# Issue order of the vector-engine recombination adds in the last stage of the FFN down projection

A Trainium2 kernel in Tile, reviewed for correctness before it was run.

## The reference

~~~python
import jax, jax.numpy as jnp
from jax import lax
import numpy as np
D_MODEL = 1024
BATCH = 1
SEQ = 512
DEPTH = 1
NORM_EPS = 1e-6
RWKV_HEAD = 64
RWKV_HEADS = D_MODEL // RWKV_HEAD
RWKV_DIM = RWKV_HEADS * RWKV_HEAD
DECAY_LORA = 64
ICLR_LORA = 64
GATE_LORA = 160
GN_EPS = 64e-5
RWKV_SPLIT = (RWKV_DIM, RWKV_DIM, RWKV_DIM, DECAY_LORA, ICLR_LORA, GATE_LORA)
RWKV_COLS = sum(RWKV_SPLIT)
NSA_HEAD = 64
NSA_HEADS = D_MODEL // NSA_HEAD
NSA_GROUPS = 4
NSA_HPG = NSA_HEADS // NSA_GROUPS
NSA_KV = NSA_GROUPS * NSA_HEAD
CMP_BLOCK = 32
CMP_STRIDE = 16
CMP_HIDDEN = 128
SLC_BLOCK = 64
N_SELECT = 16
WINDOW = 512
Q_BLOCK = 128
NSA_SPLIT = (NSA_HEADS * NSA_HEAD,) + (NSA_KV,) * 6 + (3 * NSA_HEADS,)
NSA_COLS = sum(NSA_SPLIT)
GATE_COLS = 2 * D_MODEL
IN_COLS = RWKV_COLS + NSA_COLS + GATE_COLS
D_FF = ((8 * D_MODEL // 3 + 255) // 256) * 256
CONV_W = 3
NEG_INF = -1e30
TINY = 1e-30
FORCE = 1e9
kernel_name = "hybrid_rwkv7_nsa_convffn"
def rms_norm(x, g):
    xf = x.astype(jnp.float32)
    y = xf * lax.rsqrt(jnp.mean(xf * xf, axis=-1, keepdims=True) + NORM_EPS)
    return (y * g.astype(jnp.float32)).astype(x.dtype)
def masked_softmax(s, mask, axis):
    s = jnp.where(mask, s, NEG_INF)
    e = jnp.where(mask, jnp.exp(s - jnp.max(s, axis=axis, keepdims=True)), 0.0)
    return e / jnp.maximum(jnp.sum(e, axis=axis, keepdims=True), TINY)
def alibi_slopes():
    h = jnp.arange(1, NSA_HEADS + 1, dtype=jnp.float32)
    return jnp.exp2(-8.0 * h / NSA_HEADS).reshape(NSA_GROUPS, NSA_HPG)
def split_cols(z, widths):
    return jnp.split(z, [int(c) for c in np.cumsum(widths)[:-1]], axis=-1)
def wkv7_scan(r, w, k, v, a, b):
    B, _, H, N = r.shape
    def step(state, inp):
        r_t, w_t, k_t, v_t, a_t, b_t = inp
        sa = jnp.einsum('bhvk,bhk->bhv', state, a_t)
        state = (state * w_t[:, :, None, :] + sa[..., None] * b_t[:, :, None, :]
                 + v_t[..., None] * k_t[:, :, None, :])
        return state, jnp.einsum('bhvk,bhk->bhv', state, r_t)
    tm = lambda t: jnp.moveaxis(t, 1, 0)
    state0 = jnp.zeros((B, H, N, N), jnp.float32)
    _, y = lax.scan(step, state0, (tm(r), tm(w), tm(k), tm(v), tm(a), tm(b)))
    return jnp.moveaxis(y, 0, 1)
def rwkv7_time_mix(z, mu, w0, w2, a0, a2, g2, k_k, k_a, r_k, ln_w, ln_b):
    B, S, _ = z.shape
    f32 = jnp.float32
    prev = jnp.pad(z, ((0, 0), (1, 0), (0, 0)))[:, :-1]
    z = z + (prev - z) * mu
    r, k, v, wd, ad, gd = split_cols(z, RWKV_SPLIT)
    w_log = -jax.nn.softplus(-(w0 + jnp.tanh(wd) @ w2)) - 0.5
    decay = jnp.exp(-jnp.exp(w_log.astype(f32)))
    a = jax.nn.sigmoid(a0 + ad @ a2)
    g = jax.nn.sigmoid(gd) @ g2
    heads = lambda t: t.reshape(B, S, RWKV_HEADS, RWKV_HEAD).astype(f32)
    kk = heads(k * k_k)
    kk = kk / jnp.maximum(jnp.sqrt(jnp.sum(kk * kk, axis=-1, keepdims=True)), 1e-12)
    k = k * (1.0 + (a - 1.0) * k_a)
    r_h, k_h, v_h, a_h = heads(r), heads(k), heads(v), heads(a)
    y = wkv7_scan(r_h, heads(decay), k_h, v_h, -kk, kk * a_h)
    mean = jnp.mean(y, axis=-1, keepdims=True)
    var = jnp.mean(jnp.square(y - mean), axis=-1, keepdims=True)
    y = ((y - mean) * lax.rsqrt(var + GN_EPS)).reshape(B, S, RWKV_DIM)
    y = y * ln_w.astype(f32) + ln_b.astype(f32)
    bonus = jnp.sum(r_h * k_h * r_k.astype(f32), axis=-1, keepdims=True) * v_h
    y = y + bonus.reshape(B, S, RWKV_DIM)
    return (y * g.astype(f32)).astype(z.dtype)
def nsa_attention(z, cmp_pos_k, cmp_w1_k, cmp_w2_k, cmp_pos_v, cmp_w1_v, cmp_w2_v):
    B, S, _ = z.shape
    f32 = jnp.float32
    G, HG, DH = NSA_GROUPS, NSA_HPG, NSA_HEAD
    q, kc, vc, ks, vs, kw, vw, gl = split_cols(z, NSA_SPLIT)
    q = (q.astype(f32) * DH ** -0.5).reshape(B, S, G, HG, DH).transpose(0, 2, 3, 1, 4)
    gates = jax.nn.sigmoid(gl.astype(f32)).reshape(B, S, G, HG, 3).transpose(0, 2, 3, 1, 4)
    kv = lambda t: t.astype(f32).reshape(B, S, G, DH).transpose(0, 2, 1, 3)
    n_cmp = (S - CMP_BLOCK) // CMP_STRIDE + 1
    cidx = np.arange(n_cmp)[:, None] * CMP_STRIDE + np.arange(CMP_BLOCK)[None, :]
    def compress(t, pos, w1, w2):
        blk = kv(t)[:, :, cidx] + pos.astype(f32)
        hid = jax.nn.gelu(blk.reshape(B, G, n_cmp, CMP_BLOCK * DH) @ w1.astype(f32))
        return hid @ w2.astype(f32)
    k_cmp = compress(kc, cmp_pos_k, cmp_w1_k, cmp_w2_k)
    v_cmp = compress(vc, cmp_pos_v, cmp_w1_v, cmp_w2_v)
    cmp_end = jnp.asarray(cidx[:, -1], jnp.int32)
    cmp_mid = jnp.asarray(cidx.mean(axis=1), jnp.float32)
    n_sel = S // SLC_BLOCK
    top = min(N_SELECT, n_sel)
    k_slc = kv(ks).reshape(B, G, n_sel, SLC_BLOCK, DH)
    v_slc = kv(vs).reshape(B, G, n_sel, SLC_BLOCK, DH)
    r1, r2 = SLC_BLOCK // CMP_STRIDE, CMP_BLOCK // CMP_STRIDE
    off = np.array([m - n for m in range(r1) for n in range(r2)])
    imap_np = np.arange(n_sel)[:, None] * r1 + off[None, :]
    imap_ok = jnp.asarray((imap_np >= 0) & (imap_np < n_cmp))
    imap = jnp.asarray(np.clip(imap_np, 0, n_cmp - 1), jnp.int32)
    bi = jnp.arange(B)[:, None, None, None]
    gi = jnp.arange(G)[None, :, None, None]
    k_win = jnp.pad(kv(kw), ((0, 0), (0, 0), (WINDOW, 0), (0, 0)))
    v_win = jnp.pad(kv(vw), ((0, 0), (0, 0), (WINDOW, 0), (0, 0)))
    slopes = alibi_slopes()[None, :, :, None, None]
    def block(i):
        t0 = i * Q_BLOCK
        qb = lax.dynamic_slice_in_dim(q, t0, Q_BLOCK, axis=3)
        gb = lax.dynamic_slice_in_dim(gates, t0, Q_BLOCK, axis=3)
        t = t0 + jnp.arange(Q_BLOCK, dtype=jnp.int32)
        tf = t.astype(f32)
        s_c = jnp.einsum('bghtd,bgnd->bghtn', qb, k_cmp) - slopes * (tf[:, None] - cmp_mid[None, :])
        p_c = masked_softmax(s_c, cmp_end[None, :] <= t[:, None], -1)
        o_c = jnp.einsum('bghtn,bgnd->bghtd', p_c, v_cmp)
        imp_c = jnp.sum(p_c, axis=2)
        imp = jnp.sum(jnp.where(imap_ok, imp_c[..., imap], 0.0), axis=-1)
        cur = (t // SLC_BLOCK)[:, None]
        jb = jnp.arange(n_sel, dtype=jnp.int32)[None, :]
        forced = (jb == 0) | (jb == cur) | (jb == cur - 1)
        score = jnp.where(jb <= cur, jnp.where(forced, FORCE, imp), NEG_INF)
        vals, idx = lax.top_k(score, top)
        kg = k_slc[bi, gi, idx]
        vg = v_slc[bi, gi, idx]
        pos = idx[..., None] * SLC_BLOCK + jnp.arange(SLC_BLOCK, dtype=jnp.int32)
        dist_s = t[:, None, None] - pos
        mask_s = ((vals > 0.5 * NEG_INF)[..., None] & (dist_s >= 0))[:, :, None]
        s_s = (jnp.einsum('bghtd,bgtnld->bghtnl', qb, kg)
               - slopes[..., None] * dist_s.astype(f32)[:, :, None])
        p_s = masked_softmax(s_s, mask_s, (-2, -1))
        o_s = jnp.einsum('bghtnl,bgtnld->bghtd', p_s, vg)
        kwb = lax.dynamic_slice_in_dim(k_win, t0, Q_BLOCK + WINDOW, axis=2)
        vwb = lax.dynamic_slice_in_dim(v_win, t0, Q_BLOCK + WINDOW, axis=2)
        spos = t0 - WINDOW + jnp.arange(Q_BLOCK + WINDOW, dtype=jnp.int32)
        dist_w = t[:, None] - spos[None, :]
        mask_w = (spos[None, :] >= 0) & (dist_w >= 0) & (dist_w < WINDOW)
        s_w = jnp.einsum('bghtd,bgsd->bghts', qb, kwb) - slopes * dist_w.astype(f32)
        p_w = masked_softmax(s_w, mask_w, -1)
        o_w = jnp.einsum('bghts,bgsd->bghtd', p_w, vwb)
        return gb[..., 0:1] * o_c + gb[..., 1:2] * o_s + gb[..., 2:3] * o_w
    out = lax.map(block, jnp.arange(S // Q_BLOCK, dtype=jnp.int32))
    out = out.transpose(1, 0, 4, 2, 3, 5).reshape(B, S, NSA_HEADS * DH)
    return out.astype(z.dtype)
def causal_dwconv(u, w, b):
    C = u.shape[-1]
    y = lax.conv_general_dilated(u, w[:, None, :].astype(u.dtype), window_strides=(1,),
                                 padding=[(CONV_W - 1, 0)],
                                 dimension_numbers=('NWC', 'WIO', 'NWC'),
                                 feature_group_count=C)
    return y + b
def setup_inputs(seed: int = 0) -> dict:
    key = jax.random.key(seed)
    ks = jax.random.split(key, 32)
    f32 = jnp.float32
    L = DEPTH
    nrm = lambda k, shape, scale: jax.random.normal(k, shape, f32) * scale
    gain = lambda k, n: 1.0 + 0.05 * jax.random.normal(k, (L, n), f32)
    return {
        "x": jax.random.normal(ks[0], (BATCH, SEQ, D_MODEL), f32),
        "norm_mix_pre": gain(ks[1], D_MODEL),
        "norm_mix_post": gain(ks[2], D_MODEL),
        "norm_ffn_pre": gain(ks[3], D_MODEL),
        "norm_ffn_post": gain(ks[4], D_MODEL),
        "w_in": nrm(ks[5], (L, D_MODEL, IN_COLS), D_MODEL ** -0.5),
        "rwkv_mu": jax.random.uniform(ks[6], (L, RWKV_COLS), f32),
        "rwkv_w0": jax.random.uniform(ks[7], (L, RWKV_DIM), f32, minval=-6.0, maxval=0.0),
        "rwkv_w2": nrm(ks[8], (L, DECAY_LORA, RWKV_DIM), DECAY_LORA ** -0.5),
        "rwkv_a0": nrm(ks[9], (L, RWKV_DIM), 0.1),
        "rwkv_a2": nrm(ks[10], (L, ICLR_LORA, RWKV_DIM), ICLR_LORA ** -0.5),
        "rwkv_g2": nrm(ks[11], (L, GATE_LORA, RWKV_DIM), GATE_LORA ** -0.5),
        "rwkv_k_k": 0.85 + nrm(ks[12], (L, RWKV_DIM), 0.05),
        "rwkv_k_a": 1.0 + nrm(ks[13], (L, RWKV_DIM), 0.05),
        "rwkv_r_k": nrm(ks[14], (L, RWKV_HEADS, RWKV_HEAD), 0.1),
        "rwkv_ln_w": gain(ks[15], RWKV_DIM),
        "rwkv_ln_b": nrm(ks[16], (L, RWKV_DIM), 0.02),
        "cmp_pos_k": nrm(ks[17], (L, CMP_BLOCK, NSA_HEAD), 0.1),
        "cmp_w1_k": nrm(ks[18], (L, CMP_BLOCK * NSA_HEAD, CMP_HIDDEN), (CMP_BLOCK * NSA_HEAD) ** -0.5),
        "cmp_w2_k": nrm(ks[19], (L, CMP_HIDDEN, NSA_HEAD), CMP_HIDDEN ** -0.5),
        "cmp_pos_v": nrm(ks[20], (L, CMP_BLOCK, NSA_HEAD), 0.1),
        "cmp_w1_v": nrm(ks[21], (L, CMP_BLOCK * NSA_HEAD, CMP_HIDDEN), (CMP_BLOCK * NSA_HEAD) ** -0.5),
        "cmp_w2_v": nrm(ks[22], (L, CMP_HIDDEN, NSA_HEAD), CMP_HIDDEN ** -0.5),
        "w_branch_rwkv": nrm(ks[23], (L, RWKV_DIM, D_MODEL), RWKV_DIM ** -0.5),
        "w_branch_nsa": nrm(ks[24], (L, NSA_HEADS * NSA_HEAD, D_MODEL), (NSA_HEADS * NSA_HEAD) ** -0.5),
        "w_out": nrm(ks[25], (L, D_MODEL, D_MODEL), D_MODEL ** -0.5),
        "ffn_up": nrm(ks[26], (L, D_MODEL, 2 * D_FF), D_MODEL ** -0.5),
        "ffn_conv_w": nrm(ks[27], (L, CONV_W, 2 * D_FF), CONV_W ** -0.5),
        "ffn_conv_b": nrm(ks[28], (L, 2 * D_FF), 0.02),
        "ffn_down": nrm(ks[29], (L, D_FF, D_MODEL), D_FF ** -0.5),
    }
def reference(x, norm_mix_pre, norm_mix_post, norm_ffn_pre, norm_ffn_post, w_in,
              rwkv_mu, rwkv_w0, rwkv_w2, rwkv_a0, rwkv_a2, rwkv_g2, rwkv_k_k, rwkv_k_a,
              rwkv_r_k, rwkv_ln_w, rwkv_ln_b,
              cmp_pos_k, cmp_w1_k, cmp_w2_k, cmp_pos_v, cmp_w1_v, cmp_w2_v,
              w_branch_rwkv, w_branch_nsa, w_out,
              ffn_up, ffn_conv_w, ffn_conv_b, ffn_down):
    for l in range(DEPTH):
        h = rms_norm(x, norm_mix_pre[l])
        z = h @ w_in[l]
        z_rwkv, z_nsa, z_gate = jnp.split(z, [RWKV_COLS, RWKV_COLS + NSA_COLS], axis=-1)
        o_a = rwkv7_time_mix(z_rwkv, rwkv_mu[l], rwkv_w0[l], rwkv_w2[l], rwkv_a0[l],
                             rwkv_a2[l], rwkv_g2[l], rwkv_k_k[l], rwkv_k_a[l],
                             rwkv_r_k[l], rwkv_ln_w[l], rwkv_ln_b[l])
        o_b = nsa_attention(z_nsa, cmp_pos_k[l], cmp_w1_k[l], cmp_w2_k[l],
                            cmp_pos_v[l], cmp_w1_v[l], cmp_w2_v[l])
        g_a, g_b = jnp.split(jax.nn.sigmoid(z_gate), 2, axis=-1)
        m = g_a * (o_a @ w_branch_rwkv[l]) + g_b * (o_b @ w_branch_nsa[l])
        x = x + rms_norm(m @ w_out[l], norm_mix_post[l])
        h = rms_norm(x, norm_ffn_pre[l])
        u = causal_dwconv(h @ ffn_up[l], ffn_conv_w[l], ffn_conv_b[l])
        u_gate, u_val = jnp.split(u, 2, axis=-1)
        x = x + rms_norm((jax.nn.silu(u_gate) * u_val) @ ffn_down[l], norm_ffn_post[l])
    return x
_drawn_inputs = setup_inputs
def setup_inputs(seed=0):
    import zlib
    import numpy as np
    out = dict(_drawn_inputs(seed))
    spreads = {}
    factors = {'rwkv_ln_b': 4.324, 'cmp_pos_k': 8.0, 'ffn_conv_b': 3.514}
    for name, (base, spread) in spreads.items():
        noise = np.random.default_rng([zlib.crc32(name.encode()), seed]).standard_normal(out[name].shape)
        drawn = base * np.exp(spread * noise) if base else spread * noise
        out[name] = __import__('jax').numpy.asarray(drawn.astype(out[name].dtype))
    for name, factor in factors.items():
        out[name] = (out[name] * factor).astype(out[name].dtype)
    return out
~~~

## The kernel before

This version passed the check below.

Parts that the change does not touch are left out, as marked.

~~~python
from contextlib import ExitStack
import itertools
import numpy as np
import concourse.bass as bass
import concourse.tile as tile
from concourse import mybir
from concourse._compat import with_exitstack
F32 = mybir.dt.float32
F32R = mybir.dt.float32r
AF = mybir.ActivationFunctionType
OP = mybir.AluOpType
AX = mybir.AxisListType
PSUM = bass.MemoryType.PSUM
DRAM = bass.MemoryType.DRAM
S = 512
D = 1024
KT = 8
KAPPA = float(np.exp(-0.5))
BIG = 3.0e38
NCMP = 31
V_GMIX, V_GFFN, V_MU, V_MUL, V_W0, V_A0, V_KK, V_KA, V_RK, V_LNW, V_LNB = 0, 8, 16, 40, 43, 51, 59, 67, 75, 83, 91
WB = 3
RAWB = 4
SEVEN = (10, 11, 12, 13, 14, 15, 16, 17, 18, 19, 20, 21)
SGRP = 2
UPOS = {j: i for i, j in enumerate(SEVEN + tuple(sorted(set(range(22)) - set(SEVEN))))}
RB = 4
KH, TL = 11, 4
DCH = tuple(slice(i, min(i + 2, KH)) for i in range(0, KH, 2))
TURN = ((), (0, 1, 2, 4, 6, 8), (0, 1, 3, 4, 6, 7), (3, 6, 9), (2, 5, 8), (), ())
TCH = (slice(0, 4), slice(4, 8), slice(8, 11))
WU = 2
NT = 6
NF = 2
BS, DT = 3, 4
WS = (1, 2, 3, 3)
GP = 4
PR, CR, IY, FR = 0.6, 0.5, 31, 0.5
ID, IE, RD, RR, NG0, NQ1, PX, FN = (27, 27), (51, 51), (67, 67), (1.05, 0.85), 8, 4, 3, 1.15
NW, NU, PA, SK = 13, 3, 0.25, 4
SGROUPS = tuple(SEVEN[i:i + SGRP] for i in range(0, len(SEVEN), SGRP))
GRP = (((0, 2), (1, 2)), ((0, 1), (0, 3)), ((0, 0),), ((1, 1), (1, 3)), ((1, 0),))
ONACT, FILL2 = (0, 2, 4, 6, 7, 8), (9, 9, 9, 6, 10, 10, 10, 10)
V_EPS, V_SEL, NV = 99, 101, 103
@with_exitstack
def hybrid_layer(ctx: ExitStack, tc: tile.TileContext, a, out, dbg=None, stop=None):
    nc = tc.nc
    te, ve, sc, po, sy = nc.tensor, nc.vector, nc.scalar, nc.gpsimd, nc.sync
    def pool(name, side="left", c=None):
        p = tc.tile_pool(name=name, bufs=1, side=side, reuse_waits="tile")
# ... lines 51 to 54 left out
    ps = ctx.enter_context(tc.tile_pool(name="ps", bufs=2, space=PSUM))
    wp = pool("wp", c=ctx)
    dr = ctx.enter_context(tc.tile_pool(name="dr", bufs=2, space=DRAM))
    def pj(name):
        return ps.tile([128, 512], F32, tag="pj", name=name, bufs=2)
    def px(name):
        return ps.tile([128, 512], F32, tag="px", name=name, bufs=2)
    def py(name):
        return ps.tile([128, 512], F32, tag="py", name=name, bufs=2)
    pzs = []
    def pz_pool():
        c = ExitStack()
        pzs.append((c, c.enter_context(tc.tile_pool(name=f"pz{len(pzs)}", bufs=2, space=PSUM))))
# ... lines 68 to 70 left out
    def pz(name):
        return pzs[-1][1].tile([128, 512], F32, tag="pz", name=name, bufs=2)
    def const(name, shape):
        t = con.tile(shape, F32, name=name)
# ... lines 75 to 82 left out
    hh = hp.tile([128, KT, S], F32R, name="hh")
    hl = hp.tile([128, KT, S], F32R, name="hl")
    rl = pool("rl", c=rtx)
    xp = pool("xp", c=(xctx := ExitStack()))
    xt = xp.tile([128, 4, D], F32, name="xt")
    g1r = xp.tile([1, D + 128], F32, name="g1r")
    zero = xp.tile([128, 512], F32, name="zero")
    junk = xp.tile([128, 1], F32, name="junk")
# ... lines 91 to 116 left out
    def behind(i):
        tc.add_manual_dep(i.ins, last[i.ins.engine].ins.name,
# ... lines 119 to 123 left out
    vd = con.tile([128, 80], F32, name="vd")
# ... lines 125 to 136 left out
    def split_to(src, hi, lo, name, n, eng=None, p=None, late=False, tag="raw", bufs=RAWB):
        raw = (p or wp).tile([128, n], F32, tag=tag, name=name + "r", bufs=bufs)
# ... lines 139 to 143 left out
    def split_w(src, name, late=False):
        hs, ls = [], []
        for i in range(2):
            hi = wp.tile([128, 512], F32R, tag="whi", name=f"{name}h{i}", bufs=WB)
            lw = wp.tile([128, 512], F32R, tag="wlo", name=f"{name}l{i}", bufs=WB)
# ... lines 149 to 155 left out
    def rstd_of(ss, n, name, p):
        st = p.tile([128, 2], F32, tag=name[:2] + "st", name=name, bufs=4)
# ... lines 158 to 160 left out
    def norm_x(xt, t, gb, name, p):
        ss = p.tile([128, 1], F32, tag=name + "ss", name=f"{name}ss{t}", bufs=4)
        xn = p.tile([128, D], F32, tag=name + "xn", name=f"{name}xn{t}", bufs=3 if p is xp else 2)
        if name == "n2":
            s3 = p.tile([128, 3], F32, tag=name + "s3", name=f"{name}s3{t}", bufs=4)
# ... lines 166 to 189 left out
    def bcast(p, i, name):
        g = p.tile([128, D], F32, name=name)
# ... lines 192 to 198 left out
    oad = dr.tile([8, 128, S], F32, name="oad", bufs=1)
    obd = dr.tile([8, 128, S], F32, name="obd", bufs=1)
    gtd = dr.tile([8, 2, 128, S], F32, name="gtd", bufs=1)
    bvd = dr.tile([8, 128, S], F32, name="bvd", bufs=1)
    qd = dr.tile([8, 2, 128, S], F32, name="qd", bufs=1)
    vd_ = dr.tile([4, 128, S], F32, name="vd_", bufs=1)
    fsum = [[dr.tile([len(x), 128, 512], F32, name=f"fs{i}{x[0]}", bufs=1) for i in range(4)] for x in SGROUPS]
# ... lines 206 to 220 left out
    t24d = dr.tile([KH, 128, S], F32, name="t24d", bufs=1)
    dsum = [[dr.tile([k.stop - k.start, 128, 512], F32, name=f"ds{i}{k.start}", bufs=1) for i in range(4)] for k in DCH]
# ... lines 223 to 231 left out
    gates = con.tile([128, 4, 48], F32, name="gates")
# ... lines 233 to 249 left out
    def lora_l(b):
        w = [[xp.tile([128, 512], F32R, name=f"b{b}{x}{i}") for i in range(2)] for x in "hl"]
        raw = [xp.tile([128, 512], F32, tag="raw", name=f"b{b}r{i}", bufs=6) for i in range(2)]
# ... lines 253 to 304 left out
    def rconst(name, shape, src=None):
        t = rl.tile(shape, F32, name=name)
# ... lines 307 to 318 left out
    onesr = rl.tile([128, 128], F32R, name="onesr")
    ltw = rl.tile([128, S], F32R, name="ltw")
    lta = rl.tile([128, S], F32R, name="lta")
    lg1h = rc.tile([128, S], F32R, name="lg1h")
    lg1l = rc.tile([128, S], F32R, name="lg1l")
    lg2 = rc.tile([96, S], F32R, name="lg2")
    z0 = xp.tile([128, S], F32, name="z0")
# ... lines 326 to 331 left out
    z1 = xp.tile([128, S], F32, name="z1")
# ... lines 333 to 338 left out
    glt = xp.tile([128, S], F32, name="glt")
    ve.tensor_copy(glt, p2)
    z2 = xp.tile([128, S], F32, name="z2")
# ... lines 342 to 353 left out
    onesb = wp.tile([128, 128], F32, tag="raw", name="onesb", bufs=RAWB)
# ... lines 355 to 358 left out
    kcs = con.tile([128, 4, 2, 32], F32R, name="kcs")
    vcc = con.tile([128, 4, 64], F32, name="vcc")
    KCs = []
    def cproj(kv):
        KC = cp.tile([128, 8, 130], F32, tag="KC", name=f"KC{kv}", bufs=2)
        KCs.append(KC)
        pos = cp.tile([64, 32], F32, tag="pos", name=f"pos{kv}", bufs=2)
# ... lines 366 to 369 left out
        for half in range(2):
            p = pj(f"kc{kv}{half}")
            yield from proj_steps((35 if kv == 0 else 37) + half, f"kc{kv}{half}", p)
            z = cp.tile([128, 2, 8, 32], F32, tag="z", name=f"zc{kv}{half}", bufs=2)
# ... lines 374 to 380 left out
    def compress(kv):
        w1 = cp.tile([128, 16, 128], F32, tag="w1", name=f"w1{kv}", bufs=2)
        sy.dma_start(w1, a["w1k" if kv == 0 else "w1v"])
        w2 = cp.tile([128, 64], F32, tag="w2", name=f"w2{kv}", bufs=2)
# ... lines 385 to 391 left out
        hb = cp.tile([128, 1], F32, tag="hb", name=f"hb{kv}", bufs=2)
        ve.tensor_copy(hb, ph[:, 0:1])
        u = cp.tile([128, 4, 32], F32, tag="hu", name=f"hu{kv}", bufs=2)
        w = cp.tile([128, 4, 32], F32, tag="hv", name=f"hv{kv}", bufs=2)
# ... lines 396 to 444 left out
    def gsteps(i, p_, tag="gt", bufs=2):
# ... lines 446 to 448 left out
        g = p_.tile([128, S], F32, tag=tag, name=f"gt{x}{o8}", bufs=bufs)
        evict(sc.activation(g, p, AF.Tanh, scale=0.5))
        sc.dma_start(gtd[o8, x], g)
    def plain_out(blk, name, dst, p_):
        p = pj(name)
        yield from proj_steps(blk, name, p)
        z = p_[0].tile([128, S], F32, tag=p_[1], name=name + "z", bufs=p_[2])
# ... lines 456 to 460 left out
    def inputs(p, o):
        K = o.K = rw.tile([128, S], F32, tag="K", name=f"K{p}", bufs=2)
# ... lines 463 to 467 left out
        R = o.R = rw.tile([128, S], F32, tag="R", name=f"R{p}", bufs=1)
# ... lines 469 to 474 left out
        VW = o.VW = rw.tile([128, 64 + S], F32, tag="V", name=f"V{p}", bufs=1)
# ... lines 476 to 479 left out
        o.lh = rw.tile([128, 256], F32R, tag="lh", name=f"lh{p}", bufs=1)
        o.ll = rw.tile([128, 256], F32R, tag="ll", name=f"ll{p}", bufs=1)
        split_to(a["lwa"][p], o.lh, o.ll, f"lw{p}", 256)
    def group_tiles(g):
        o = G[g]
        o.AR = [rG.tile([128, 2, S], F32, tag=f"AR{i}", name=f"AR{g}{i}") for i in range(GP)]
        o.GS = rG.tile([128, 1 + GP, 8, 2, 64], F32, tag="GS", name=f"GS{g}")
        o.BKT = [rG.tile([128, 8, 128], F32, tag=f"BKT{i}", name=f"BKT{g}{i}") for i in range(GP)]
        o.UV = rG.tile([128, 8, GP, 2, 64], F32, tag="UV", name=f"UV{g}")
        o.LV = rG.tile([128, GP, 8, 64], F32, tag="LV", name=f"LV{g}")
        o.TT = rG.tile([128, GP, 8, 64], F32, tag="TT", name=f"TT{g}")
        o.Dc = rG.tile([128, GP, 8], F32, tag="Dc", name=f"Dc{g}")
        for h in range(2):
            po.memset(o.TT[64 * h + 32:64 * h + 64, :, :, 0:32], 0.0)
    def prep(p, o, gr=None):
        K, R, VW, lh, ll = o.K, o.R, o.VW, o.lh, o.ll
        V = VW[:, 64:]
        kkc = vec[:, V_KK + p:V_KK + p + 1]
        Q = rw.tile([128, S], F32, tag="T", name=f"Q{p}", bufs=NT)
        Ql = rw.tile([128, S], F32R, tag="T", name=f"Ql{p}", bufs=NT)
        Qh = rw.tile([128, S], F32R, tag="T", name=f"Qh{p}", bufs=NT)
# ... lines 501 to 506 left out
        C = rw.tile([128, S], F32, tag="T", name=f"C{p}", bufs=NT)
        T = rw.tile([128, S], F32, tag="T", name=f"T{p}", bufs=NT)
        sc.activation(T, pw, AF.Tanh, scale=0.5, bias=hw0[:, p:p + 1])
        po.tensor_scalar(T, T, -0.5 * KAPPA, -0.5 * KAPPA, op0=OP.mult, op1=OP.add)
        ve.tensor_tensor_scan(C, rmask, T, 0.0, op0=OP.mult, op1=OP.add)
        pa = pz(f"pa{p}")
        te.matmul(pa, lh[:, 128:], lta, start=True, stop=False)
        te.matmul(pa, ll[:, 128:], lta, start=False, stop=True)
        sc.activation(pa, pa, AF.Tanh, scale=0.5, bias=ha0[:, p:p + 1])
        F = rw.tile([128, S], F32, tag="T", name=f"F{p}", bufs=NT)
        sc.activation(F, pa, AF.Identity, scale=hka[:, p:p + 1], bias=oka[:, p:p + 1])
        pb = pz(f"pb{p}")
        te.matmul(pb, onesr, Qh, start=True, stop=False)
# ... lines 520 to 522 left out
        EC = rw.tile([128, 8, 65], F32, tag="EC", name=f"EC{p}", bufs=1)
        EN = rw.tile([128, S], F32, tag="T", name=f"EN{p}", bufs=NT)
# ... lines 525 to 531 left out
        KB = rw.tile([128, 8, 2, 64], F32, tag="KB", name=f"KB{p}", bufs=1)
        A = rw.tile([128, S], F32, tag="T", name=f"A{p}", bufs=NT)
        ve.scalar_tensor_tensor(A, pa, 1.0, EN, op0=OP.add, op1=OP.mult)
        ve.scalar_tensor_tensor(A, K, kkc, A, op0=OP.mult, op1=OP.mult)
        ve.scalar_tensor_tensor(Q.rearrange(c8, t=64), K.rearrange(c8, t=64), kkc, EC[:, :, 0:64],
# ... lines 537 to 545 left out
        rbh = o.rbh = rw.tile([128, S], F32R, tag="T", name=f"rbh{p}", bufs=NT)
        sc.activation(rbh, F, AF.Copy)
        rbl = o.rbl = rw.tile([128, S], F32R, tag="T", name=f"rbl{p}", bufs=NT)
# ... lines 549 to 552 left out
    def couple(p, o, gr, i):
        R, VW, Q, EC, KB = o.R, o.VW, o.Q, o.EC, o.KB
        AR = gr.AR[i]
# ... lines 556 to 608 left out
        bv = rw.tile([128, S], F32, tag="T", name=f"bv{p}", bufs=NT)
# ... lines 610 to 613 left out
    def invert(gr, g):
        yield
        XL = rh_.tile([128, 2, 32, 32], F32, tag="XB", name=f"XL{g}", bufs=2)
        LU, XU = XL[:, 0], XL[:, 1]
        TM = rh_.tile([128, 256], F32, tag="TM", name=f"TM{g}", bufs=1)
# ... lines 619 to 626 left out
        XP = pz_pool().tile([128, 32, 32], F32, name=f"XP{g}", bufs=1)
# ... lines 628 to 639 left out
        x1 = gr.x1 = rh_.tile([128, 2, 32, 32], F32, tag="XB", name=f"x1{g}", bufs=2)
# ... lines 641 to 652 left out
        XT = LU.rearrange("p i u -> p u i")
# ... lines 654 to 659 left out
    def recur(gr, g):
        x1 = gr.x1
        TT = gr.TT
        XN = x1[:, 0].rearrange("p c u -> p u c")
# ... lines 664 to 711 left out
        YT = gr.YT = rh_.tile([128, 4, GP, 2, 64], F32, tag="XB", name=f"YT{g}", bufs=2)
# ... lines 713 to 735 left out
        st = gr.st = rh_.tile([128, 2, 4, 2 * GP], F32, tag="gst", name=f"gst{g}", bufs=1)
        sq = gr.sq = {}
        def stat1(a, keep):
            Y8 = YT[:, a].rearrange("p i h v -> p (i h) v")
            keep(ve.tensor_reduce(st[:, 0, a], Y8, axis=AX.X, op=OP.add))
            ve.tensor_scalar(st[:, 0, a], st[:, 0, a], 1.0 / 64, None, op0=OP.mult)
            po.tensor_tensor(Y8, Y8, st[:, 0, a, :, None].to_broadcast([128, 2 * GP, 64]), op=OP.subtract)
            sq[a] = rh_.tile([128, 2 * GP, 64], F32, tag="TB", name=f"SQ{g}{a}", bufs=1)
            sc.activation(sq[a], Y8, AF.Square)
        def stat2(a, keep):
            keep(ve.tensor_reduce(st[:, 1, a], sq[a], axis=AX.X, op=OP.add))
        def free(i):
            return i
        St = None
        for c in range(8):
            xw, xs = px(f"xw{g}{c}"), px(f"xs{g}{c}")
            if c:
# ... lines 753 to 758 left out
                W = rh_.tile([128, GP, 64], F32, tag="W", name=f"W{g}{c}", bufs=1)
# ... lines 760 to 762 left out
                if c < 7:
                    SD = rh_.tile([128, GP, 64], F32, tag="SD", name=f"SD{g}{c}", bufs=1)
                    po.tensor_tensor(SD, St, gr.Dc[:, :, c, None].to_broadcast([128, GP, 64]), op=OP.mult)
            else:
                W = gr.LV[:, :, 0, :]
# ... lines 768 to 778 left out
            if c < 7:
# ... lines 780 to 783 left out
                SN = rh_.tile([128, GP, 64], F32, tag="S", name=f"S{g}{c + 1}", bufs=2)
# ... lines 785 to 795 left out
    def finish(gr, g):
# ... lines 797 to 810 left out
        for i in range(GP):
# ... lines 812 to 815 left out
            gh = rh_.tile([128, 256], F32R, tag="gh", name=f"gh{p}", bufs=1)
            gl = rh_.tile([128, 128], F32R, tag="gl", name=f"gl{p}", bufs=1)
            raw = rh_.tile([128, 256], F32, tag="TM", name=f"g2{p}r", bufs=1)
# ... lines 819 to 826 left out
            bvl = rh_.tile([128, S], F32, tag=("bvl", "TB")[g == 0 and i % 2], name=f"bvl{p}", bufs=1)
# ... lines 828 to 833 left out
            y2 = bvl if g == 0 else rh_.tile([128, S], F32, tag="TB", name=f"y2{p}", bufs=1)
# ... lines 835 to 856 left out
    G = [P(), P()]
    for g in range(2):
        G[g].ld = dr.tile([2, GP, 8, 2, 32, 32], F32, tag="ld", name=f"ld{g}", bufs=2)
        G[g].l2 = dr.tile([GP, 8, 2, 32, 32], F32, tag="l2", name=f"l2{g}", bufs=2)
# ... lines 861 to 892 left out
    kst = [nk.tile([128, 2, 2, S], F32R, name=f"kst{g}") for g in range(2)]
    dist = nk.tile([128, S], F32, name="dist")
    sy.dma_start(dist, a["dist"])
    cdist = nk.tile([128, 4, 32], F32, name="cdist")
    sy.dma_start(cdist, a["cdist"])
    cmask = nk.tile([128, 4, 32], F32, name="cmask")
    sy.dma_start(cmask, a["cmask"])
    qs = {}
    def qload(p8):
        qs[p8] = []
        for e in range(2):
            q = nk.tile([128, S], F32R, tag="qs", name=f"qs{p8}{e}", bufs=4)
# ... lines 905 to 913 left out
    def ztile(name, dt=F32):
        return zp[0].tile([128, S], dt, tag=zp[1], name=name, bufs=zp[2])
# ... lines 916 to 951 left out
    vt = na.tile([128, 4, 512], F32, name="vt")
    kst += [na.tile([128, 2, 2, S], F32R, name=f"kst{g}") for g in (2, 3)]
    vcp = na.tile([128, 4, 2, 128], F32R, name="vcp")
# ... lines 955 to 974 left out
    def compressed(p8, o):
# ... lines 976 to 981 left out
        s = o.s = nw.tile([128, 8, 32], F32, tag="sc", name=f"sc{p8}", bufs=2)
        t8 = nw.tile([128, 2, 8], F32, tag="sct", name=f"sct{p8}", bufs=2)
# ... lines 984 to 1003 left out
    def score(p8, o):
# ... lines 1005 to 1008 left out
        for e in range(2):
            h = 2 * p8 + e
            rh.append(nw.tile([128, S], F32, tag="rh", name=f"rh{h}", bufs=4))
            po.tensor_scalar(rh[e], dist, float(2.0 ** (-8.0 * (h + 1) / 16)), 1.0, op0=OP.mult, op1=OP.mult)
            st.append(nw.tile([128, 4, 8], F32, tag="stt", name=f"stt{h}", bufs=4))
# ... lines 1014 to 1030 left out
        for e, qb in ((0, 3), (0, 2), (1, 3), (1, 2), (0, 1), (0, 0), (1, 1), (1, 0)):
# ... lines 1032 to 1048 left out
            for b in range(2):
                sb = nw.tile([128, n], F32, tag=f"p{qb}{b}", name=f"p{h}{qb}{b}", bufs=4 if qb else 3)
# ... lines 1051 to 1064 left out
    def values(p8, o):
# ... lines 1066 to 1068 left out
        def compressed_turned():
# ... lines 1070 to 1074 left out
            pct = nw.tile([128, S], F32R, tag="pct", name=f"pct{p8}", bufs=1)
# ... lines 1076 to 1078 left out
        def turned(k):
            m, parts = [], []
            for e in range(2):
# ... lines 1082 to 1090 left out
                m.append(nw.tile([128, S], F32, tag="PT", name=f"PT{p8}{e}{k}", bufs=6))
# ... lines 1092 to 1102 left out
        def end():
# ... lines 1104 to 1107 left out
            o8 = nw.tile([128, S], F32, tag="o8", name=f"o8{p8}", bufs=1)
# ... lines 1109 to 1134 left out
    def load_branch(x, src, sh, sl, last=None):
        for k in range(KT):
# ... lines 1137 to 1139 left out
            else:
                t = st_.tile([128, S], F32, tag="t", name=f"t{x}{k}", bufs=4)
# ... lines 1142 to 1144 left out
    def branch(x, o8, sh, sl):
        g = st_.tile([128, S], F32, tag="g", name=f"g{x}{o8}", bufs=2)
# ... lines 1147 to 1177 left out
    for p8 in range(8):
# ... lines 1179 to 1200 left out
        if p8 == PX - 1:
# ... lines 1202 to 1208 left out
            ms = [st_.tile([128, S], F32, name=f"ms{o8}") for o8 in range(8)]
# ... lines 1210 to 1215 left out
    mh = mp.tile([128, KT, S], F32R, name="mh")
    ml = mp.tile([128, KT, S], F32R, name="ml")
    wo_w = {}
    def wo_load(i, p=None):
        half, k = divmod(i, KT)
        q, kk = divmod(k, 2)
        if i < NW:
            hi, lo = (mp.tile([128, 512], F32R, name=f"wo{x}{i}") for x in "hl")
        else:
            hi, lo = (wp.tile([128, 512], F32R, tag=f"w{x}", name=f"wo{x}{i}", bufs=WB) for x in ("hi", "lo"))
        split_to(a["wo"][half, q][:, kk * 512:kk * 512 + 512], hi, lo, f"wok{i}", 512, ve if i < NW else po, p, late=i < NW)
        wo_w[half, k] = hi, lo
    with pool("bp", "left") as bp:
        spb = [bp.tile([128, KT, S], F32R, name=f"sp{y}") for y in range(2)]
# ... lines 1230 to 1247 left out
    cvec = fx.tile([128, 176], F32, name="cvec")
# ... lines 1249 to 1251 left out
    def stat(acc, res, t, gb, name, p):
        ss = p.tile([128, 3], F32, tag=name + "ss", name=f"{name}ss{t}", bufs=4)
        ve.tensor_tensor(res[:, t, :], acc, gb[:, 0:512], op=OP.mult)
        junk = p.tile([128, 512], F32, tag=name + "jk", name=f"{name}jk{t}", bufs=1)
        sc.activation(junk, acc, AF.Square, accum_out=ss[:, 0:1])
        return ss
    def post(acc, res, ss, gb, name, p, t, each, x2):
        junk = p.tile([128, 512], F32, tag=name + "jk", name=f"{name}jl{t}", bufs=1)
        sc.activation(junk, acc, AF.Square, accum_out=ss[:, 1:2])
        tm = p.tile([128, 512], F32, tag=name + "tm", name=f"{name}tm{t}", bufs=2)
# ... lines 1262 to 1269 left out
    x2 = op.tile([128, 4, D], F32, name="x2")
    x2d = dr.tile([4, 128, D], F32, name="x2d", bufs=1)
# ... lines 1272 to 1276 left out
    def wo_tok(t, banks):
        ss = op.tile([128, 3], F32, tag="p1ss", name=f"p1ss{t}", bufs=4)
        ag = []
        for half in range(2):
# ... lines 1281 to 1288 left out
            junk = op.tile([128, 512], F32, tag="p1jk", name=f"p1jk{t}{half}", bufs=1)
            sc.activation(junk, acc, AF.Square, accum_out=ss[:, half:half + 1])
            tm = op.tile([128, 512], F32, tag="p1tm", name=f"p1tm{t}{half}", bufs=4)
# ... lines 1292 to 1302 left out
    def first(b):
        hs, ls = [], []
        for i in range(2):
            hs.append(f4.tile([128, 512], F32R, name=f"u4h{b}{i}"))
            ls.append(f4.tile([128, 512], F32R, name=f"u4l{b}{i}"))
            split_to(a["up4"][b % 2, i, UPOS[b // 2]], hs[i], ls[i], f"u4{b}{i}", 512, (po, ve)[i])
        up4.append((hs, ls))
    def half_up(b, half):
# ... lines 1311 to 1336 left out
    with pool("ff") as ff:
        ah = ff.tile([128, 22, S], F32R, name="ah")
        al = ff.tile([128, 22, S], F32R, name="al")
# ... lines 1340 to 1343 left out
        forms = [[fu.tile([128, hf, 256], F32R, name=f"tf{i}{x}") for x in "hl"] for i in range(4)]
        def quarter(t, r, c):
            return t[:, r * hf:(r + 1) * hf, (lft, rgt)[c]]
        def token_forms():
            with pool("tr", "left") as tr_:
                raws = [{(r, n): tr_.tile([128, 2, 256], F32, tag=f"tr{r}{n}", name=f"tr{c}{r}{n}", bufs=1)
                         for r in range(2) for n in range(2)} for c in range(2)]
                def load(c, r, n):
                    ks = slice(2 * c, 2 * c + 2)
                    keep(ve.tensor_tensor(raws[c][r, n], quarter(h2h, r, n)[:, ks].bitcast(F32),
                                          quarter(h2l, r, n)[:, ks].bitcast(F32), op=OP.add))
                def diff(c, o, x, y):
                    keep(ve.tensor_tensor(raws[c][o], raws[c][x], raws[c][y], op=OP.subtract))
                def high(c, i, o):
                    keep(sc.activation(forms[i][0][:, 2 * c:2 * c + 2], raws[c][o], AF.Copy))
                def low(c, i, o):
                    keep(ve.tensor_tensor(forms[i][1][:, 2 * c:2 * c + 2], raws[c][o],
                                          forms[i][0][:, 2 * c:2 * c + 2].bitcast(F32), op=OP.subtract))
                for c in range(2):
# ... lines 1363 to 1383 left out
            yield
        keep = tc.keep_in_program_order
        ring = itertools.count()
        def form_w(src, name, eng):
            n = next(ring)
            p_, tags, b = (wp, ("raw", "whi", "wlo"), (RAWB, WB)) if n % 8 % 3 == 1 else (sw, ("sraw", "shi", "slo"), (4, 5))
            hi = p_.tile([128, 512], F32R, tag=tags[1], name=name + "h", bufs=b[1])
            lo = p_.tile([128, 512], F32R, tag=tags[2], name=name + "l", bufs=b[1])
# ... lines 1392 to 1403 left out
        def seven(j):
# ... lines 1405 to 1417 left out
            u2, u4 = (sw.tile([128, 256], F32, tag=f"u{i}", name=f"su{i}{j}", bufs=1) for i in (2, 4))
# ... lines 1419 to 1422 left out
            prod(v[:, rgt], forms[0])
            add(u4, v[:, rgt], u2)
            prod(t[:, rgt], forms[2])
            prod(g[:, lft], tok(1, 0), first=False)
            add(v[:, rgt], t[:, rgt], u4)
            prod(g[:, rgt], tok(1, 1))
            add(g[:, rgt], g[:, rgt], u4, OP.subtract)
            prod(t[:, rgt], forms[3], first=False)
            add(v[:, lft], t[:, rgt], u2)
# ... lines 1432 to 1434 left out
        for j in range(22):
# ... lines 1436 to 1444 left out
            for x in range(2):
# ... lines 1446 to 1459 left out
                u = fu.tile([128, S], F32, tag=f"u{x}", name=f"u{blk}", bufs=2)
# ... lines 1461 to 1470 left out
                sc.activation(us[0], us[0], AF.Silu)
                po.tensor_tensor(us[1], us[0], us[1], op=OP.mult)
                y = us[1]
            else:
                sc.activation(sv_[0], us[0], AF.Silu)
                y = sv_[1] if j >= KH else us[1]
                ve.tensor_tensor(y, us[1], sv_[0], op=OP.mult)
            if j < KH:
                (po if sv_ is None else ve).tensor_tensor(y[:, rgt], y[:, rgt], y[:, lft], op=OP.subtract)
            sc.activation(ah[:, j, :], y, AF.Copy)
            ve.tensor_tensor(al[:, j, :], y, ah[:, j, :].bitcast(F32), op=OP.subtract)
            if j >= KH:
                if j == KH:
                    t2ctx = ExitStack()
                    t2 = pool("t2", "left", t2ctx)
                else:
                    sy.dma_start(t24d[j - 1 - KH], t24)
                t24 = t2.tile([128, S], F32, tag="t24", name=f"t24{j}", bufs=2)
                ve.tensor_tensor(t24[:, lft], y[:, rgt], ah[:, j - KH, rgt].bitcast(F32), op=OP.subtract)
                po.tensor_tensor(t24[:, lft], t24[:, lft], al[:, j - KH, rgt].bitcast(F32), op=OP.subtract)
                ve.tensor_tensor(t24[:, rgt], y[:, lft], t24[:, lft], op=OP.subtract)
            if j == 1:
                f4ctx.close()
        po.dma_start(t24d[21 - KH], t24)
        t2ctx.close()
        sctx2.close()
        fuctx.close()
        with pool("ep") as ep:
            res2 = ep.tile([128, 4, 512], F32, name="res2")
            pa, u4 = ([ep.tile([128, 512], F32, name=f"{n}{i}") for i in range(2)] for n in ("pa", "uf"))
            t24 = ep.tile([128, KH, S], F32, name="t24")
            g3 = ep.tile([128, D], F32, name="gb4")
            s2, x2 = {}, {}
            def store(t, hs):
                sy.dma_start(out[t * 128:(t + 1) * 128, hs], x2[t][:, hs])
            def load_x2(n):
                x = ep.tile([128, 2, D], F32, tag="x2b", name=f"x2b{n}", bufs=1)
                for i in range(2):
                    t = 2 * n + i
                    x2[t] = x[:, i, :]
                    keep(sy.dma_start(x2[t], x2d[t]))
            def tok(y, r, n, k):
                return y[:, r * KH:r * KH + KH, n * 256:n * 256 + 256][:, k]
            def put(x, r, n, c):
                keep(sc.activation(tok(ah, r, n, c), x, AF.Copy))
                keep(ve.tensor_tensor(tok(al, r, n, c), x, tok(ah, r, n, c).bitcast(F32), op=OP.subtract))
            def turn():
                for c in TCH:
                    keep(sy.dma_start(t24[:, c], t24d[c].rearrange("k p f -> p k f")))
                    yield
                for c in TCH:
                    x = ep.tile([128, 4, 256], F32, tag="tt", name=f"tt{c.start}", bufs=2)[:, :c.stop - c.start]
                    keep(ve.tensor_tensor(x, tok(ah, 0, 0, c).bitcast(F32), t24[:, c, lft], op=OP.subtract))
                    yield
                    keep(ve.tensor_tensor(x, x, tok(al, 0, 0, c).bitcast(F32), op=OP.add))
                    yield
                    put(x, 0, 0, c)
                    yield
                for c in TCH:
                    put(t24[:, c, lft], 0, 1, c)
                    yield
                for c in TCH:
                    put(t24[:, c, rgt], 1, 0, c)
                    yield
            turned = turn()
            ring = itertools.count()
            def down_w(f, k):
                n = next(ring)
                src = a["down4"][f[0], f[1], k] if isinstance(f, tuple) else dsum[k // 2][f][k % 2]
                if n < WB:
                    hi, lo = (wp.tile([128, 512], F32R, tag=t, name=f"dw{t}{n}", bufs=WB) for t in ("whi", "wlo"))
                else:
                    hi, lo = (y[:, (n - WB) % 8, :] for y in (h2h, h2l))
                p_, tag, b = (wp, "raw", RAWB) if n < 8 or n % 8 >= 4 else (ep, "draw", 4)
                raw = p_.tile([128, 512], F32, tag=tag, name=f"dw{n}r", bufs=b)
                load, high = sy.dma_start(raw, src), sc.activation(hi, raw, AF.Copy)
                if n >= 8:
                    keep(load)
                    keep(high)
                low = (po if n % 3 == 1 else ve).tensor_tensor(lo, raw, hi.bitcast(F32), op=OP.subtract)
                if n >= 8:
                    keep(low)
                return hi, lo
            def mms(p, r, n, k, i, w, first, last):
                ks = slice(n * 256 + i * 128, n * 256 + i * 128 + 128)
                xh, xl = (y[:, r * KH + k, ks] for y in (ah, al))
                te.matmul(p, xh, w[0], start=first, stop=False)
                te.matmul(p, xh, w[1], start=False, stop=False)
                te.matmul(p, xl, w[0], start=False, stop=last)
            def down(m, f, r, n, bank, side=iter(())):
                p = [bank(f"dn{m}{i}") for i in range(2)]
                for k in range(KH - TL if m == 6 else KH):
                    w = down_w(f, k)
                    for i in range(2):
                        mms(p[i], r, n, k, i, w, k == 0, k == KH - 1)
                    if k in TURN[m]:
                        next(turned)
                    if k % 3 == 0:
                        next(ws, None)
                    if k > 6:
                        next(side, None)
                for _ in side:
                    pass
                return p
            def add(o, x, y, op=OP.add):
                return ve.tensor_tensor(o, x, y, op=op)
            def copies(p):
                for i in range(2):
                    keep(sc.activation(pa[i], p[i], AF.Copy))
                    yield
            def first_half(p):
                keep(sy.dma_start(g3, a["norms"][3:4, :].to_broadcast([128, D])))
                for i in range(2):
                    keep(add(p[i], p[i], pa[i]))
                    yield
                    s2[i] = stat(p[i], res2, i, g3, "p2", ep)
                    yield
            def second_half(p, q, v):
                load_x2(1)
                for i in range(2):
                    keep(add(pa[i], p[i], pa[i], OP.subtract))
                    keep(add(u4[i], q[i], pa[i]))
                    yield
                    keep(add(v[i], v[i], u4[i], OP.subtract))
                    s2[2 + i] = stat(v[i], res2, 2 + i, g3, "p2", ep)
                    yield
            p1 = down(0, (0, 0), 0, 0, px)
            p2 = down(1, (0, 1), 1, 0, py, copies(p1))
            p5 = down(2, 0, 0, 1, pz, first_half(p2))
            p4 = down(3, 3, 1, 1, pj)
            p = down(4, 1, 0, 1, px)
            p7 = down(5, 2, 0, 0, py, second_half(p, p5, p4))
            p = down(6, (1, 1), 1, 0, px)
            load_x2(0)
            tail = [down_w((1, 1), k) for k in range(KH - TL, KH)]
            for i in range(2):
                add(pa[i], p7[i], pa[i])
                add(p7[i], p7[i], u4[i])
                post(p7[i], res2, s2[2 + i], g3, "p2", ep, 2 + i, store, x2)
            for i in range(2):
                for k in range(KH - TL, KH):
                    mms(p[i], 1, 0, k, i, tail[k - KH + TL], False, k == KH - 1)
                add(p[i], p[i], pa[i])
                post(p[i], res2, s2[i], g3, "p2", ep, i, store, x2)
    fctx.close()
    hctx.close()
def layout(inp):
    f = np.float32
    w_in = np.asarray(inp["w_in"])[0]
    def blocks(w):
        n = w.shape[1] // 128
        k = w.shape[0] // 128
        return np.ascontiguousarray(w.reshape(k, 128, n, 128).transpose(2, 1, 0, 3).reshape(n, 128, k * 128))
    r0, n0, g0 = 0, 3360, 3360 + 2608
    cols = [w_in[:, 3072:3200], w_in[:, 3200:3328],
            np.concatenate([w_in[:, 3328:3360], w_in[:, n0 + 2560:n0 + 2608], np.zeros((1024, 48), f)], axis=1)]
    for p in range(8):
        for s in range(3):
            cols.append(w_in[:, s * 1024 + p * 128:s * 1024 + (p + 1) * 128])
    cols.append(w_in[:, n0:n0 + 1024])
    for o in (1024, 1280, 1536, 2048, 1792, 2304):
        cols.append(w_in[:, n0 + o:n0 + o + 256])
    cols.append(w_in[:, g0:])
    d = {"wf": blocks(np.concatenate(cols, axis=1))}
    def halves(w):
        k = w.shape[0] // 256
        n = w.shape[1] // 512
        return np.ascontiguousarray(w.reshape(k, 2, 128, n, 512).transpose(3, 0, 2, 1, 4).reshape(n, k, 128, 1024))
    d["wb"] = np.stack([blocks(np.asarray(inp["w_branch_rwkv"])[0]), blocks(np.asarray(inp["w_branch_nsa"])[0])])
    d["wo"] = halves(np.asarray(inp["w_out"])[0])
    up = blocks(np.asarray(inp["ffn_up"])[0])
    order = np.arange(44).reshape(2, 22).T.ravel()
    up = up[order].reshape(22, 2, 128, 2, 512)
    d["up4"] = np.ascontiguousarray(up.transpose(1, 3, 0, 2, 4)[:, :, sorted(UPOS, key=UPOS.get)])
    d["down4"] = np.ascontiguousarray(np.asarray(inp["ffn_down"])[0].reshape(2, 11, 128, 2, 512).transpose(3, 0, 1, 2, 4))
    d["x"] = np.asarray(inp["x"])[0]
    col = lambda v: np.asarray(v).reshape(-1, 128).T
    mu = np.asarray(inp["rwkv_mu"])[0]
    vec = np.zeros((128, NV), f)
    vec[:, V_GMIX:V_GMIX + 8] = col(inp["norm_mix_pre"])
    vec[:, V_GFFN:V_GFFN + 8] = col(inp["norm_ffn_pre"])
    vec[:, V_MU:V_MU + 24] = col(mu[:3072])
    vec[:, V_MUL:V_MUL + 2] = col(mu[3072:3328])
    vec[:32, V_MUL + 2] = mu[3328:]
    for c, k in ((V_W0, "rwkv_w0"), (V_A0, "rwkv_a0"), (V_KK, "rwkv_k_k"), (V_KA, "rwkv_k_a"), (V_RK, "rwkv_r_k"),
                 (V_LNW, "rwkv_ln_w"), (V_LNB, "rwkv_ln_b")):
        vec[:, c:c + 8] = col(inp[k])
    cw = np.asarray(inp["ffn_conv_w"])[0].reshape(3, 44, 128)
    cb = np.asarray(inp["ffn_conv_b"])[0].reshape(44, 128)
    cc = np.concatenate([cw, cb[None]])[:, order]
    d["cvec"] = cc.transpose(2, 1, 0).reshape(128, 176).astype(f)
    vec[:, V_EPS] = 1e-6
    vec[:, V_EPS + 1] = 64e-5
    vec[:, V_SEL:V_SEL + 2] = (np.arange(128)[:, None] // 32 % 2 == np.arange(2)[None]).astype(f)
    d["vec"] = vec
    pairs = lambda w: np.asarray(w).reshape(-1, 8, 128).transpose(1, 0, 2)
    w2, a2, g2 = (pairs(np.asarray(inp[n])[0]) for n in ("rwkv_w2", "rwkv_a2", "rwkv_g2"))
    d["lwa"] = np.concatenate([np.concatenate([v, v], axis=1) for v in (w2, a2)], axis=2)
    d["g2"] = np.concatenate([g2[:, :128], np.concatenate([g2[:, 128:]] * 3 + [np.zeros((8, 32, 128), f)], axis=1)],
                             axis=2)
    for n, s in (("k", "k"), ("v", "v")):
        d["w1" + n] = np.ascontiguousarray(np.asarray(inp["cmp_w1_" + s])[0].reshape(16, 128, 128).transpose(1, 0, 2))
        d["w2" + n] = np.asarray(inp["cmp_w2_" + s])[0]
        d["pos" + n] = np.ascontiguousarray(np.asarray(inp["cmp_pos_" + s])[0].T)
    d["norms"] = np.concatenate([np.asarray(inp[n]) for n in ("norm_mix_pre", "norm_mix_post", "norm_ffn_pre",
                                                               "norm_ffn_post")])
    d["ident"] = np.eye(128, dtype=f)
    i64 = np.arange(128) % 64
    t64 = np.arange(64)
    d["mask"] = np.concatenate([i64[:, None] < t64[None], i64[:, None] <= t64[None]], axis=1).astype(f)
    d["rmask"] = np.broadcast_to((np.arange(S) % 64 != 0).astype(f), (128, S)).copy()
    hb = np.arange(128) // 64
    d["onesb"] = (hb[:, None] == hb[None]).astype(f)
    dist = np.arange(128)[:, None] + 384 - np.arange(512)[None]
    d["dist"] = np.where(dist >= 0, -dist, -1e30).astype(f)
    t = np.arange(512)
    n = np.arange(32)
    ok = (n[None] * 16 + 31 <= t[:, None]) & (n[None] < NCMP)
    mid = n * 16 + 15.5
    cb = np.where(ok, -(t[:, None] - mid[None]), -1e30)
    d["cdist"] = np.ascontiguousarray(cb.astype(f).reshape(4, 128, 32).transpose(1, 0, 2))
    d["cmask"] = np.ascontiguousarray(ok.astype(f).reshape(4, 128, 32).transpose(1, 0, 2))
    return d
def kernel(**inputs):
    import concourse.bacc as _bacc
    from concourse.bass_utils import run_bass_kernel_spmd as _run
    nc = _bacc.Bacc("TRN2", target_bir_lowering=False, num_devices=1, dynamic_dma_scratch_size=1024)
    arrays, args = {}, {}
    for name, v in layout(inputs).items():
        v = np.ascontiguousarray(v)
        arrays[f"in_{name}_dram"] = v
        args[name] = nc.dram_tensor(f"in_{name}_dram", v.shape, mybir.dt.from_np(v.dtype), kind="ExternalInput").ap()
    res = nc.dram_tensor("out_0_dram", (S, D), F32, kind="ExternalOutput").ap()
    with tile.TileContext(nc) as tc:
        hybrid_layer(tc, args, res)
    r = _run(nc, [arrays], core_ids=[0])
    return np.asarray(r.results[0]["out_0_dram"]).reshape(1, S, D)
~~~

## The change

The down projection is built from seven block products, which are recombined on VectorE and handed to `post` for the norm, the residual add and the store. The change puts the four adds that fold `p7` with `pa` and `u4` under `tc.keep_in_program_order`, as the neighbouring recombination adds and weight splits already are. VectorE should then issue them at a fixed place, after the splits of the last weights and before the final four contraction steps. The arithmetic is unchanged.

~~~diff
--- before.py
+++ after.py
@@ -1603,10 +1603,10 @@
             p = down(6, (1, 1), 1, 0, px)
             load_x2(0)
             tail = [down_w((1, 1), k) for k in range(KH - TL, KH)]
             for i in range(2):
-                add(pa[i], p7[i], pa[i])
-                add(p7[i], p7[i], u4[i])
+                keep(add(pa[i], p7[i], pa[i]))
+                keep(add(p7[i], p7[i], u4[i]))
                 post(p7[i], res2, s2[2 + i], g3, "p2", ep, 2 + i, store, x2)
             for i in range(2):
                 for k in range(KH - TL, KH):
                     mms(p[i], 1, 0, k, i, tail[k - KH + TL], False, k == KH - 1)
~~~

## The check

The check is the build for the chip, then a run in the instruction-level simulator with its race detector on. The run must end, and the outputs must be finite and agree with the reference within bounds. The ways it can end:

A. it passes
B. a data race: two accesses to the same memory (SBUF, PSUM or DRAM) that nothing orders, a PSUM bank conflict among them
C. a semaphore race: a wait that different increments can meet, or an increment or clear that is not ordered with a wait and can change what the wait sees
D. deadlock or hang: instructions wait on each other for ever, whether the build finds the cycle, the simulator stops, or the run times out
E. NaN or inf turns up in an output or on the way
F. wrong values: finite, but they differ from the reference by more than the check allows
G. a read of memory that was never written or still holds another tile's data, or an access out of bounds
H. the build refuses the kernel: no space, an operand or instruction that the hardware rules do not allow, or a check of the builder such as low-precision accumulation
I. the chip stops the program with an error

## The review, before the run

Operands, dtypes and shapes are those of the version that passed. Only the order is constrained further, so the risk lies in the ordering graph.

**What is kept just before the adds.** `load_x2(0)` issues two `keep(sy.dma_start(x2[t], x2d[t]))`. Next, `tail = [down_w((1, 1), k) ...]` issues four weights.

The counter: `down` 0 to 5 use 6 × 11 = 66 weights (n = 0..65). `down(6)` uses `KH - TL` = 7 (n = 66..72). The tail is therefore n = 73..76, all with `n >= 8`, so load, high and low are all kept.

The lows go to `po if n % 3 == 1 else ve`: 73 and 76 on GpSimd, 74 and 75 on VectorE. The new kept adds come after the VectorE lows of 74 and 75. Those lows need the SP loads of 74 and 75, which are kept behind the two loads of `load_x2(0)` on the same SP engine.

**The x2 buffer (least trust).** `load_x2` allocates `tag="x2b", bufs=1`. `load_x2(1)` runs first, inside `second_half`, and puts tokens 2 and 3 into `x2b1`. `load_x2(0)` then wants the same single slot for `x2b0`.

Its first DMA cannot take the slot until every accessor of `x2b1` is done. These include `post(p7[i], ..., 2 + i, store, x2)` and its `store`, which reads `x2[t][:, hs]` for t = 2 and 3. Those instructions are traced after `load_x2(0)`, so the old version relied on the scheduler moving the adds and posts ahead of it. It could: neither the adds nor `store` was kept, and their inputs come from `down(5)` and `second_half`.

**The chain after the change:**
1. `load_x2(0)` waits for the release of `x2b1`, hence for the posts and stores of tokens 2 and 3.
2. Each of those posts reads `p7[i]`, written by `keep(add(p7[i], p7[i], u4[i]))`.
3. That add is held behind the kept VectorE low of weight 75.
4. That low needs the raw load of weight 75.
5. That load is held behind `load_x2(0)` on SP.

This closes a cycle. If the kept order spans all engines instead of each one, the cycle is shorter: the add directly follows `load_x2(0)`. A different scheduler priority cannot break it, because every edge is either data, slot release or kept order. The slot is demanded while its holder cannot finish, so the scheduler should report it at build time.

**Checked and found safe**
- `px` banks: `down(6)` reuses the banks of `down(4)`. Their last readers are the kept adds of `second_half`, issued inside `down(5)`.
- `py` banks: `p7` is the last allocation of that tag shown, with both buffers live.
- `hi`/`lo` slices `(n - WB) % 8`: tail weights 73..76 reuse the slices of 65..68. Their matmuls lie in `down(5)` and the start of `down(6)` and do not need the adds.
- Raw slots: 73..75 use `draw` and 76 uses `raw`, four buffers each. Earlier holders free them through their own high and low.
- `pa` and `u4`: `second_half` writes them, the adds read them, and the later `add(p[i], p[i], pa[i])` follows by data.
- PSUM operands: `add(p7[i], p7[i], u4[i])` has one PSUM input, within the limit on the Trainium skill's "PSUM — Partial Sum Buffer" page.
- Numerics and uninitialised reads: same values and same tiles as before.

The remaining doubt is whether `keep_in_program_order` is a hard constraint. Its use on the weight ring suggests that it is.

Chances: A 6%, B 1%, C 1%, D 89%, E 0%, F 1%, G 1%, H 1%, I 0%.

Forecast: D.

## The result

The version deadlocked.

~~~text
DeadlockException: Deadlock detected!
Tile x2b0_12618 (needed by I-12619, InstDMACopy from kernel.py::1511) is waiting for a slot of tag 'x2b' of pool 'ep' (bufs=1); all of that tag's slots are held by x2b1_12499.
If the tiles on a line above must be live at the same time, raise bufs= for their tag or give some of them another tag.
  line 1704, in kernel: with tile.TileContext(nc) as tc:
~~~

## The repair

A later version passed the same check. Against the failing version:

~~~diff
--- before.py
+++ after.py
@@ -1595,24 +1595,24 @@
                     s2[2 + i] = stat(v[i], res2, 2 + i, g3, "p2", ep)
                     yield
             p1 = down(0, (0, 0), 0, 0, px)
             p2 = down(1, (0, 1), 1, 0, py, copies(p1))
             p5 = down(2, 0, 0, 1, pz, first_half(p2))
             p4 = down(3, 3, 1, 1, pj)
             p = down(4, 1, 0, 1, px)
             p7 = down(5, 2, 0, 0, py, second_half(p, p5, p4))
             p = down(6, (1, 1), 1, 0, px)
-            load_x2(0)
             tail = [down_w((1, 1), k) for k in range(KH - TL, KH)]
             for i in range(2):
                 keep(add(pa[i], p7[i], pa[i]))
                 keep(add(p7[i], p7[i], u4[i]))
                 post(p7[i], res2, s2[2 + i], g3, "p2", ep, 2 + i, store, x2)
+            load_x2(0)
             for i in range(2):
                 for k in range(KH - TL, KH):
                     mms(p[i], 1, 0, k, i, tail[k - KH + TL], False, k == KH - 1)
                 add(p[i], p[i], pa[i])
                 post(p[i], res2, s2[i], g3, "p2", ep, i, store, x2)
     fctx.close()
     hctx.close()
 def layout(inp):
     f = np.float32
~~~

## Which parts matter

Each of these was run through the same check:

- only the part of the repair at lines 1610 to 1610 (from `for i in range(2):`) of the failing version: deadlocked, as before

## Why

The fault is an order that cannot be met between one buffer slot and the kept instructions.

**Holder and waiter in code order.**
1. `load_x2(1)` comes first. It is the first statement of `second_half`, which runs as the side generator of `down(5, ...)`. It allocates `x2b1` under `tag="x2b", bufs=1` and writes tokens 2 and 3.
2. `load_x2(0)` comes after `down(6, ...)`. It asks for `x2b0` in the same single slot. Its DMAs are `keep(sy.dma_start(x2[t], x2d[t]))`. The first of them, at i = 0, must bring the slot.
3. `tail = [down_w((1, 1), k) ...]` follows, with kept loads, highs and lows.
4. The loop with the two newly kept adds and `post(p7[i], ..., 2 + i, store, x2)` comes last. Its `store` sends `x2[t][:, hs]` for t = 2 and 3, which lie in `x2b1`.

So the holder is the earlier tile, and its last users come after the waiter in the code. Before the change this worked because nothing tied the adds to the waiter. The scheduler could run them and their posts while the kept load stood waiting.

**The cycle after the change.** `x2b0` waits for `x2b1` to be released, which needs the stores of tokens 2 and 3. Those need the posts, which read `p7[i]` after `keep(add(p7[i], p7[i], u4[i]))`.

That add is kept behind the VectorE lows of the tail. Seven `down` calls use 66 + 7 = 73 weights, so the tail is n = 73 to 76. `po if n % 3 == 1 else ve` puts 74 and 75 on VectorE. Their lows need their raw loads, which are kept on `sy` behind the load of `x2b0`.

The message reports the slot edge of this cycle: `x2b0_12618` waits for tag `x2b`, and all of its slots are "held by x2b1_12499".

**The repair.** It moves `load_x2(0)` below the loop, which is one deletion and one insertion. The tail loads, the kept adds and the posts of tokens 2 and 3 then all precede the waiter, and none depends on it. `x2b1` can be released, then `x2b0` loaded.

This is a cure: the edge that closed the cycle is gone, and the adds stay kept. In either place the load cannot start before `x2b1` is free; what the move does to the run time was not measured.

**What each half does.** The insertion at line 1610 alone was run and deadlocked as before, because the early call was still in place. The deletion is therefore a necessary part of this repair. Deletion alone was not run. It would leave `x2` without entries 0 and 1, which the last loop uses, so the insertion is needed for the program to be complete. Every line of the repair belongs to this one move.

**Not settled.** The runs do not show whether `keep_in_program_order` orders each engine separately or all kept instructions together. The cycle closes either way. A load placed between `tail` and the loop might depend on that answer (not run). The message's other advice, more buffers for `x2b`, was also not run, and the printed code does not show whether `ep` has room.

## On a chip

Nothing was run, in the simulator or on a chip: the message comes from the scheduler inside `with tile.TileContext(nc) as tc:`. The cycle is a real one, made of data, slot and kept-order edges: issued as waits in that order it could never finish. The Trainium skill's "Debugging Trainium Hangs" page gives unsatisfiable dependencies or semaphore waits as one usual cause of a hang.

## The review in hindsight

The review forecast the deadlock and named the tag, the holder, the waiter and the way back to the add. The deciding step was to ask who still uses `x2b1` when `load_x2(0)` wants the slot, and to find those users below it in the code: "the old version relied on the scheduler moving the adds and posts ahead of it". Counting the weights to n = 73..76 then showed that the tail puts lows on VectorE, so the chain closes even if order is kept per engine.

One detail is loose. For an order across all engines it says "the add directly follows `load_x2(0)`", but the kept loads, highs and lows of the four tail weights lie between them. The add follows only through those, which does not change the cycle.

## What to carry to other kernels

When an instruction is newly pinned to program order, look at everything kept before it and ask whether any of that waits for a slot. With one buffer per tag, the last users of the old tile must not depend on the first write of the new tile or on anything that the kept order holds behind it. If they do, one way out, the one taken here, is to place the new tile's load after those users and before its own readers and to remove the earlier call; here, adding a later call while the early one stayed still deadlocked.
